# A change to a kernel

A Trainium2 kernel in raw Bass. Each change is traced through the code before it is run; then its result is given, and at the end why.

## The inputs

From the reference program:

~~~python
D_MODEL = 1024
BATCH = 1
SEQ = 1024
DEPTH = 1
DEC_BATCH = 1
DEC_SEQ = 256
PAST_LEN = 128
D_MIX = D_MODEL
D_CONV = D_MIX // 2
D_FOURIER = D_MIX - D_CONV
CONV_HEADS = 8
FOURIER_GROUPS = 8
FOURIER_GROUP_DIM = D_FOURIER // FOURIER_GROUPS
CONV_WIDTH = 3
CONV_PAD = (CONV_WIDTH - 1) // 2
D_IN = 3 * D_CONV + D_FOURIER
N_EXPERTS = 16
CAPACITY_FACTOR = 2
D_FF = 2816
EPS = 1e-6
kernel_name = "hybrid_conv_fourier_ec_encoder"
_drawn_inputs = setup_inputs
def setup_inputs(seed: int = 0) -> dict:
    key = jax.random.key(seed)
    ks = jax.random.split(key, 16)
    f32 = jnp.float32
    nrm = lambda k, shape, scale: jax.random.normal(k, shape, f32) * scale
    gain = lambda k, shape: 1.0 + 0.02 * jax.random.normal(k, shape, f32)
    return {
        "x_prompt": jax.random.normal(ks[0], (BATCH, SEQ, D_MODEL), f32),
        "x_sample": jax.random.normal(ks[1], (DEC_BATCH, DEC_SEQ, D_MODEL), f32),
        "norm_mix": gain(ks[2], (DEPTH, D_MODEL)),
        "w_in": nrm(ks[3], (DEPTH, D_MODEL, D_IN), D_MODEL ** -0.5),
        "conv_w": nrm(ks[4], (DEPTH, CONV_WIDTH, D_CONV), CONV_WIDTH ** -0.5),
        "g_conv": gain(ks[5], (DEPTH, D_CONV)),
        "g_fourier": gain(ks[6], (DEPTH, D_FOURIER)),
        "w_out": nrm(ks[7], (DEPTH, D_MIX, D_MODEL), D_MIX ** -0.5),
        "norm_ffn": gain(ks[8], (DEPTH, D_MODEL)),
        "w_router": nrm(ks[9], (DEPTH, D_MODEL, N_EXPERTS), D_MODEL ** -0.5),
        "w_gate": nrm(ks[10], (DEPTH, N_EXPERTS, D_MODEL, D_FF), D_MODEL ** -0.5),
        "w_up": nrm(ks[11], (DEPTH, N_EXPERTS, D_MODEL, D_FF), D_MODEL ** -0.5),
        "w_down": nrm(ks[12], (DEPTH, N_EXPERTS, D_FF, D_MODEL), D_FF ** -0.5),
        "norm_final": gain(ks[13], (D_MODEL,)),
    }
def setup_inputs(seed=0):
    import zlib
    import numpy as np
    out = dict(_drawn_inputs(seed))
    spreads = {}
    factors = {'g_conv': 4.461, 'g_fourier': 4.509, 'norm_ffn': 5.091, 'norm_final': 2.739}
    for name, (base, spread) in spreads.items():
        noise = np.random.default_rng([zlib.crc32(name.encode()), seed]).standard_normal(out[name].shape)
        drawn = base * np.exp(spread * noise) if base else spread * noise
        out[name] = __import__('jax').numpy.asarray(drawn.astype(out[name].dtype))
    for name, factor in factors.items():
        out[name] = (out[name] * factor).astype(out[name].dtype)
    return out
~~~

## The kernel

This version passes the check below. Parts that the changes do not touch are left out, as marked.

~~~python
from contextlib import ExitStack
import concourse.bass as bass
import numpy as np
from concourse import mybir
F32 = mybir.dt.float32
F32R = mybir.dt.float32r
U32 = mybir.dt.uint32
ALU = mybir.AluOpType
ACT = mybir.ActivationFunctionType
AX_X = mybir.AxisListType.X
P = 128
D = 1024
SEQ, DEC = 1024, 256
T = SEQ + DEC
# ... lines 15 to 19 left out
E = 16
F = 2816
FB = F // P
HID = 4 * P
NC = F // HID + 1
INS = 4 * NC - 2
CAP, CAPS = 2 * SEQ // E, 2 * DEC // E
C = CAP + CAPS
UNITS = INS + FB // 2
FW = 2 * P
KH = KD // 2
LASTS = [1 + 4 * c for c in range(NC)]
BATCH = ((0, 1), (2, 3), (4, 5))
NB = len(BATCH)
DOWNS = (INS + 6, UNITS - 1)
ENDS = [LASTS[b[-1]] for b in BATCH] + list(DOWNS)
LAST_ENDS = ENDS[:NB] + [INS + 4, UNITS - 1]
TURNS = [min(n for n in range(len(ENDS)) if ENDS[n] > LASTS[c]) for c in range(NC)]
SAMPLE = NC + len(DOWNS)
UNIT = 2 * D
QS = P // CAPS
DQ = D // QS
RAW = 11
SPL = 3
EPS = 1e-6
HE = SEQ // 4 + 2
HO = SEQ // 4
SE = DEC // 4 + 2
SO = DEC // 4
LARGE = 2 * HE + 2 * HO
SMALL = 2 * SE + 2 * SO
HB = SEQ // 4 // P
BIG = HB * LARGE + HE
FOLDS = 7
AB_T = T
HALF = SEQ // 2
FX = 7
ROWS_STOP = {1: (0, 1, 2)}
SQUARES = {8: 0, 10: 1, 12: 2}
ROWS_UNIT = {INS + 1: (3,), INS + 2: (4,), INS + 3: (5,), INS + 6: (6,), INS + 7: (7, 8), INS + 8: (9,)}
GROUPS = ((0, 4), (4, 8), (8, TILES))
# ... lines 61 to 67 stand in the diff
RING = 3
ENDS0 = [RAW - 2] + ENDS[1:]
PIECE = (((0, 0, P), (1, 0, P), (2, 0, 2 * P)), ((3, P, P), (4, 0, P), (5, 0, P), (6, P, P)), ((7, P, P), (8, 0, 2 * P)), ((9, 0, 2 * P),))
PIECES = len(PIECE)
WIDE = [sum(w for _, _, w in p) for p in PIECE]
WAVE = (((0, P, 2 * P), (3 * P, 4 * P)), ((5 * P, 6 * P), (7 * P, 8 * P)))
WAVE_S = 9 * P
WAVES_AT = (0, 2, 3)
def slot_of(i):
    return (i + RAW - EARLY) % RAW
def build(nc, x, norm_mix, w_in, conv_w, g_conv, g_fourier, w_out, norm_ffn, w_router, w_gate, w_up, w_down,
          norm_final, dft_d, dft_s, out):
    acc = nc.dram_tensor("acc_dram", (T, D), F32).ap()
    xn_d = nc.dram_tensor("xn_dram", (T, D), F32).ap()
    x_t = x.rearrange("(t p) d -> t p d", p=P)
    acc_q = acc.rearrange("t (q d) -> (t q) d", q=QS)
    acc_t = acc.rearrange("(t p) d -> t p d", p=P)
    xn_t = xn_d.rearrange("(t p) d -> t p d", p=P)
    xn_q = xn_d.rearrange("t (q d) -> (t q) d", q=QS)
    out_t = out.rearrange("(t p) d -> t p d", p=P)
    out_q = out.rearrange("t (q d) -> (t q) d", q=QS)
    win_v = w_in[0].rearrange("(k p) e -> p k e", p=P)
    wout_v = w_out[0].rearrange("(k p) d -> k p d", p=P)
    gate_v = w_gate[0].rearrange("e (k p) f -> e p k f", p=P)
    up_v = w_up[0].rearrange("e (k p) f -> e p k f", p=P)
    down_v = w_down[0].rearrange("e (b p) d -> e p b d", p=P)
    with ExitStack() as ctx:
        base = 16512
        def at(name, offset, shape, dt=F32):
            return nc.alloc_sbuf_tensor_at(name, shape, dt, offset=base + offset)
        def sem(name):
            return ctx.enter_context(nc.semaphore(name))
        KB = 1024
# ... lines 101 to 121 left out
        hTs = [at(f"hTs{n}", o * KB + 256, [P, KH, DEC]) for n, o in enumerate((193, 202))]
        piece = [at(f"piece{n}", (181 + 4 * n) * KB, [P, KD, P]) for n in range(RING)]
        us = [at(f"us{n}", o * KB + 256, [P, DEC]) for n, o in enumerate((197, 198, 200))]
        tcs = at("tcs", 199 * KB + 256, [P, DEC])
        sqs = at("sqs", 201 * KB + 256, [P, DEC])
        vs = at("vs", 117 * KB, [P, DEC + 2])
        qcs = at("qcs", 118 * KB + 256, [P, DEC])
        sums = at("sums", 198 * KB + 256, [P, SEQ])
        fold = at("fold", 90 * KB, [P, T])
        tmp = at("tmp", 195 * KB + 512, [P, T // 2])
        tab_h = at("tab_h", 80 * KB, [P, BIG], F32R)
        tab_l = at("tab_l", 164 * KB, [P, BIG], F32R)
        tsm = at("tsm", 190 * KB + 512, [P, 2, SMALL], F32R)
        qcp = at("qcp", 192 * KB + 768, [P, HE + HO + SE + SO])
        qf = at("qf", 164 * KB, [P, T])
        sqf = at("sqf", 169 * KB, [P, T])
        woc_h = at("woc_h", 100 * KB, [P, JH, D], F32R)
        woc_l = [at(f"woc_l{k}", (164 + 4 * k) * KB, [P, D], F32R) for k in range(JH)]
        woc_raw = at("woc_raw", 164 * KB, [P, JH, D])
        wof_raw = [at(f"wof_raw{k}", o * KB, [P, D]) for k, o in enumerate((148, 156, 48, 36))]
        wof_h = at("wof_h", 0, [P, JH, D], F32R)
        wof_l = [at(f"wof_l{k}", o * KB, [P, D], F32R) for k, o in enumerate((40, 44, 48, 36))]
        ysh = [at(f"ysh{n}", o * KB, [P, KD, P], F32R) for n, o in enumerate((140, 20))]
        ysl = [at(f"ysl{n}", o * KB, [P, KD, P], F32R) for n, o in enumerate((144, 16))]
        xr = [at(f"xr{n}", o * KB, [P, D]) for n, o in enumerate((52, 64))]
        xn = at("xn", 56 * KB, [P, 2, D])
        xnT = [at(f"xnT{n}", o * KB, [P, KD, P]) for n, o in enumerate((24, 28, 32, 76, 91, 95))]
        gffn = at("gffn", 68 * KB, [P, D])
        x1t = at("x1t", 160 * KB, [P, D])
        lgT = [at(f"lgT{n}", o * KB, [P, P]) for n, o in enumerate((75, 104))]
        aff = at("aff", 72 * KB, [P, 3, TILES, E])
        A0 = at("A0", 149 * KB, [E, HALF])
        A1 = at("A1", 151 * KB, [E, HALF])
        v0 = at("v0", 153 * KB, [E, CAP])
        v1 = at("v1", 153 * KB + 512, [E, CAP])
        i0 = at("i0", 154 * KB, [E, CAP], U32)
        i1 = at("i1", 154 * KB + 512, [E, CAP], U32)
        i0f = at("i0f", 155 * KB, [E, CAP])
        i1f = at("i1f", 155 * KB + 512, [E, CAP])
        keep = at("keep", 156 * KB, [E, CAP])
# ... lines 162 to 175 stand in the diff
        g = at("g", 48 * KB, [P, FB * GB], F32R)
        gs = at("gs", 72 * KB, [P, FB, CAPS])
        xT = at("xT", 76 * KB, [P, 2, KD, P], F32R)
        xTs = at("xTs", 84 * KB, [P, KD, CAPS])
        xg = at("xg", 86 * KB, [P, D])
        xgs = at("xgs", 90 * KB, [P, DQ])
        yP = at("yP", 94 * KB, [P, D])
        yS = at("yS", 98 * KB, [P, DQ])
        pv = at("pv", 110 * KB, [P, 3, HID])
        sv = at("sv", 108 * KB, [P, HID])
        svs = at("svs", 205 * KB, [P, 2, P])
        pvs = at("pvs", 75 * KB, [P, 2, P])
        fx = [at(f"fx{n}", o * KB, [P, D]) for n, o in enumerate((86, 90, 94, 86, 90, 94, 181, 185, 189, 193))]
        gfinq = at("gfinq", 98 * KB, [P, DQ])
        accP = at("accP", 99 * KB, [P, D])
        accS = at("accS", 103 * KB, [P, DQ])
        fj = at("fj", 99 * KB, [P, D])
        gfin = at("gfin", 104 * KB, [P, D])
        same = at("same", 206 * KB, [P, P])
        M0 = 116 * KB + 256
        M1 = 206 * KB + 512
        ident = at("ident", M1, [P, P])
        gmix = at("gmix", M1 + 512, [P, KD])
        gm2 = at("gm2", M1 + 544, [P, KD])
        cw = at("cw", M1 + 576, [P, 3, JH])
        ones = at("ones", M1 + 640, [P, 2])
        eps = at("eps", M1 + 1312, [P, 1])
        rt2 = at("rt2", M1 + 1344, [P, 2])
        ss = at("ss", M1 + 672, [P, 4])
        rr = at("rr", M1 + 704, [P, 4])
        rn = at("rn", M1 + 736, [P, 2, TILES])
        rm = at("rm", M1 + 832, [P, 2, TILES])
        idxT = at("idxT", M1 + 928, [P, 48], U32)
        gateT = at("gateT", M1 + 1120, [P, 48])
        wr = at("wr", 74 * KB, [P, KD, CAPS])
        gidx = at("gidx", M0, [P, 2], U32)
        sidx = at("sidx", M0 + 32, [P, 2], U32)
# ... lines 213 to 220 left out
        qidxT = at("qidxT", M0 + 384, [P, E], U32)
        ps = ctx.enter_context(nc.psum_tensor("ps", [P, 8, 512], F32))
        psf = ps[:, :, :].rearrange("p b n -> p (b n)")
        def bank(b, n=1):
# ... lines 225 to 290 left out
        lg_ps = sem("lg_ps")
# ... lines 292 to 301 left out
        lists_ps = sem("lists_ps")
        listed = sem("listed")
# ... lines 304 to 307 left out
        raw_in = [sem(f"raw_in{s}") for s in range(RAW)]
        sh_ok = sem("sh_ok")
# ... lines 310 to 347 left out
        frt_ok = sem("frt_ok")
        fr_ok = sem("fr_ok")
        fo_ok = sem("fo_ok")
        def turned_home(t):
            return t % 4 if t < PT else t - PT + 4
        def sample_ops(j):
            return 2 + (5 + 6 * (j - 1) if j else 0)
        def first_block(c):
            return 4 * c - 2 if c else 0
        def blocks(c):
            return 4 if c else 2
        def first_unit(c):
            return LASTS[c - 1] + 1 if c else 0
        def chunk_of(i):
            return (i + 2) // 4
        def up_bank(c):
            if c == 0:
                return bank(3)[:, 0:FW]
            return bank((0, 4)[c % 2])
        def gate_bank(c):
            if c == 0:
                return bank(3)[:, FW:2 * FW]
            return bank((1, 5)[c % 2])
        def turned(c):
            return bank((3, 7)[c % 2])[:, 0:blocks(c) * P].rearrange("p (b n) -> p b n", b=blocks(c))
        def turned_s(b):
            return bank(3 if b == NB - 1 else 6)
        def batch_blocks(b):
            first = first_block(BATCH[b][0])
            return first, sum(blocks(c) for c in BATCH[b])
        def three(eng, o, a_h, a_l, b_h, b_l, first, last):
            eng.matmul(o, a_h, b_h, start=first, stop=False, skip_group_check=True)
# ... lines 380 to 386 stand in the diff
            def load_win(n):
                if n < JH:
                    col = 3 * DH + n * P
                else:
                    j, q = divmod(n - JH, 3)
                    col = (1, 2, 0)[q] * DH + j * P
                sp.dma_start(win_raw[:, n % 2, :, :], win_v[:, :, col:col + P]).then_inc(win_in[n % 2], 16)
            for t in range(2):
                sp.dma_start(xt[:, t, :], x_t[t]).then_inc(raw_in[t], 16)
            sp.dma_start(gmix[:, :], norm_mix[0].rearrange("(k p) -> p k", p=P), allow_slow_non_contiguous=True).then_inc(gmix_in, 16)
            load_win(0)
            for t in range(2, 5):
                sp.dma_start(xt[:, t, :], x_t[t]).then_inc(raw_in[t], 16)
            load_win(1)
            for t in range(5, TILES):
                sp.dma_start(xt[:, t, :], x_t[t]).then_inc(raw_in[t], 16)
            sp.dma_start(gm2[:, 0:JH], g_conv[0].rearrange("(k p) -> p k", p=P), allow_slow_non_contiguous=True).then_inc(const_in, 16)
            sp.dma_start(gm2[:, JH:KD], g_fourier[0].rearrange("(k p) -> p k", p=P), allow_slow_non_contiguous=True).then_inc(const_in, 16)
            for i in range(3):
                sp.dma_start(cw[:, i, :], conv_w[0, i].rearrange("(k p) -> p k", p=P), allow_slow_non_contiguous=True).then_inc(const_in, 16)
            for n in range(2, PROJ):
                sp.wait_ge(winl_ok, n - 1)
                load_win(n)
                if n == 12:
                    sp.wait_ge(nrm_ps, 1)
                    for k in range(JH):
                        sp.dma_start(woc_raw[:, k, :], wout_v[k]).then_inc(woc_in, 16)
            def load_piece(m):
                j, q = divmod(m, 3)
                col = (1, 2, 0)[q] * DH + j * P
                sp.dma_start(piece[m % RING][:, :, :], win_v[:, :, col:col + P]).then_inc(piece_in[m % RING], 16)
            sp.wait_ge(u_done, PROJ - 1)
# ... lines 419 to 426 left out
            def load_unit(e, i):
                if i < INS:
                    c = chunk_of(i)
                    w, kn = blocks(c) * P, KD // blocks(c)
                    fs = slice(first_block(c) * P, first_block(c) * P + w)
                    r = i - first_unit(c)
                    ks = slice(r * kn, (r + 1) * kn)
                    dst = unit_at(e, i).rearrange("p (k f) -> p k f", k=kn)
                    sp.dma_start(dst[:, :, 0:w], up_v[e, :, ks, fs]).then_inc(raw_in[slot_of(i)], 16)
                    sp.dma_start(dst[:, :, w:2 * w], gate_v[e, :, ks, fs]).then_inc(raw_in[slot_of(i)], 16)
                else:
                    j = i - INS
                    src = down_v[e, :, 2 * j:2 * j + 2, :]
                    dst = raw[:, slot_of(i), :].rearrange("p (b d) -> p b d", b=2)
                    sp.dma_start(dst, src).then_inc(raw_in[slot_of(i)], 16)
# ... lines 442 to 457 left out
            for m in range(RING, SBLK):
                sp.wait_ge(u_done, PROJ + 1 + m - RING + 1)
                load_piece(m)
            sp.wait_ge(u_done, PROJ + 1 + SBLK)
            load_unit(0, 0)
            load_unit(0, 1)
            sp.wait_ge(nrm_ps, 3)
            sp.wait_ge(ysl_ok, 2 * PT + 2)
            for i in range(2, 5):
                load_unit(0, i)
            sp.wait_ge(oc_done, PT + 1)
            load_unit(0, 5)
            load_unit(0, 6)
            sp.wait_ge(routed, 1)
            load_unit(0, 7)
            sp.wait_ge(x2_ok, PT + 2)
            sp.dma_start(acc_t[PT], xr[0][:, :]).then_inc(acc_out[0], 16)
            sp.wait_ge(x1_ok, TILES + 1)
            sp.wait_ge(oc_done, PT + 2)
            load_unit(0, 8)
            load_unit(0, 9)
            load_unit(0, 10)
            sp.wait_ge(xn_ok, PT + 3)
            sp.dma_start(xn_t[PT], xn[:, 0, :]).then_inc(xn_out[0], 16)
            sp.wait_ge(x2_ok, PT + 3)
            sp.dma_start(acc_t[PT + 1], xr[1][:, :]).then_inc(acc_out[1], 16)
            sp.wait_ge(xn_ok, PT + 4)
            sp.dma_start(xn_t[PT + 1], xn[:, 1, :]).then_inc(xn_out[1], 16)
            def released(i):
                if i < INS:
                    return chunk_of(i) + 1
# ... lines 489 to 495 stand in the diff
                for i in range(UNITS):
                    if i < RAW:
                        sp.wait_ge(pe_s, e * SAMPLE + (released(i - RAW + UNITS) - SAMPLE))
                    else:
                        sp.wait_ge(pe_s, e * SAMPLE + released(i - RAW))
                    load_unit(e, i)
            for s in range(4):
                sp.wait_ge(f_out[s], 16 * STORE.count(s))
            sp.wait_ge(z_out, 32)
        @block.gpsimd
        def _(pool):
            for s, n in ((of_done, 2), (x1_ok, 1), (x2_ok, 1), (xn_ok, 2), (nT_ps, 2),
                         (acc_out[0], 16), (acc_out[1], 16), (xn_out[0], 16), (xn_out[1], 16),
                         (yS_ok, 1)):
                pool.sem_inc(s, n)
            pool.memset(ident[:, :], 0.0).then_inc(ident_ok, 1)
            pool.memset(ones[:, :], 1.0).then_inc(ident_ok, 1)
            pool.memset(eps[:, :], EPS).then_inc(ident_ok, 1)
            pool.wait_ge(ident_ok, 3)
            pool.affine_select(out=ident[:, :], in_=ident[:, :], compare_op=ALU.not_equal, fill=1.0, base=0,
                               pattern=[[-1, P]], channel_multiplier=1).then_inc(ident_ok, 1)
            sv_ = dft_s.rearrange("h p n -> p h n")
            pool.wait_ge(xs_ok, 7)
            pool.dma_start(dd[:, :, :], dft_d.rearrange("p (h n) -> p h n", h=2)).then_inc(dd_in, 16)
            pool.dma_start(tab_h[:, :], sv_[:, 0, 0:BIG]).then_inc(tab_in, 16)
            pool.dma_start(tab_l[:, :], sv_[:, 1, 0:BIG]).then_inc(tab_in, 16)
            pool.dma_start(tsm[:, :, :], sv_[:, :, BIG:]).then_inc(tab_in, 16)
            def folds_of(j):
                H1, Q1 = SEQ // 2, SEQ // 4
                half_ = sums[:, :].rearrange("p (h s) -> p h s", h=2)
                quarter = fold[:, 0:SEQ].rearrange("p (q m) -> p q m", q=4)
# ... lines 527 to 571 left out
            pool.memset(wr[:, :, E:CAPS], 0.0).then_inc(wr_ok, 1)
# ... lines 573 to 579 left out
            pool.memset(vs[:, DEC + 1:DEC + 2], 0.0).then_inc(ps_ok, 1)
            for j in range(JH):
# ... lines 582 to 584 left out
                pool.tensor_tensor(vs[:, 1:DEC + 1], us[0][:, :], us[1][:, :], ALU.mult).then_inc(ps_ok, 1)
# ... lines 586 to 613 left out
                                        bass.IndirectOffsetOnAxis(gidx[:, 0:1], 0)).then_inc(xg_in[0], 16)
                pool.indirect_dma_start(xgs[:, :], None, xn_q,
                                        bass.IndirectOffsetOnAxis(gidx[:, 1:2], 0)).then_inc(xg_in[1], 16)
            def scatter(e, first=False):
                if not first:
                    pool.wait_ge(added[0], e * 16)
                    pool.wait_ge(added[1], e * 16)
                pool.tensor_copy(sidx[:, 0:1], idxT[:, bass.ds(e, 1)]).then_inc(cg_ok, 1)
                pool.tensor_copy(sidx[:, 1:2], qidxT[:, bass.ds(e, 1)]).then_inc(cg_ok, 1)
                pool.tensor_copy(cgate[:, 0:1], gateT[:, bass.ds(e, 1)]).then_inc(cg_ok, 1)
                pool.tensor_copy(cgate[:, 1:2], gateT[:, bass.ds(e + 32, 1)]).then_inc(cg_ok, 1)
                pool.wait_ge(cg_ok, e * 4 + 4)
                pool.wait_ge(yP_ok, e + 1)
                pool.sem_inc(lone, 1)
                pool.indirect_dma_start(acc, bass.IndirectOffsetOnAxis(sidx[:, 0:1], 0), yP[:, :], None,
                                        compute_op=ALU.add).then_inc(added[0], 16)
                pool.wait_ge(yS_ok, e + 2)
                pool.sem_inc(lone, 1)
                pool.indirect_dma_start(acc_q, bass.IndirectOffsetOnAxis(sidx[:, 1:2], 0), yS[:, :], None,
                                        compute_op=ALU.add).then_inc(added[1], 16)
            pool.wait_ge(listed, 1)
            for s in range(2):
                pool.wait_ge(xn_out[s], 16 * (PT // 2 + 1))
            pool.wait_ge(ysl_ok, 2 * PT + 4)
            pool.indirect_dma_start(xg[:, :], None, xn_d[0:SEQ, :],
                                    bass.IndirectOffsetOnAxis(idxT[:, 0:1], 0)).then_inc(xg_in[0], 16)
            pool.sem_inc(asked, 1)
            first_sum(PT + 1, 1)
            pool.wait_ge(listed, 2)
            for s in range(2):
                pool.wait_ge(xn_out[s], 16 * (TILES // 2 + 1))
                pool.wait_ge(acc_out[s], 16 * (TILES // 2 + 1))
# ... lines 646 to 652 stand in the diff
                gather(e + 1, e + 1)
                scatter(e)
            def load_rows(t):
                pool.dma_start(fx[t][:, :], acc_t[t]).then_inc(f_in[HOME[t]], 16)
            def store_rows(t):
                pool.wait_ge(fo_ok, t + 1)
                pool.dma_start(out_t[t], fx[t][:, :]).then_inc(f_out[STORE[t]], 16)
            pool.wait_ge(added[0], (E - 1) * 16)
            pool.wait_ge(added[1], (E - 1) * 16)
            pool.tensor_copy(sidx[:, 0:1], idxT[:, E - 1:E]).then_inc(cg_ok, 1)
            pool.tensor_copy(sidx[:, 1:2], qidxT[:, E - 1:E]).then_inc(cg_ok, 1)
            pool.tensor_copy(cgate[:, 0:1], gateT[:, E - 1:E]).then_inc(cg_ok, 1)
            pool.tensor_copy(cgate[:, 1:2], gateT[:, E + 31:E + 32]).then_inc(cg_ok, 1)
            pool.dma_start(gfin[:, :], norm_final.partition_broadcast(P)).then_inc(gfin_in, 16)
            for q in range(QS):
                pool.dma_start(gfinq[q * CAPS:(q + 1) * CAPS, :],
                               norm_final[q * DQ:(q + 1) * DQ].partition_broadcast(CAPS)).then_inc(gfin_in, 16)
            pool.wait_ge(xg_ps, E)
            pool.wait_ge(xgs_ps, E)
            for t in range(3):
                load_rows(t)
            pool.wait_ge(sh_ok, (E - 1) * UNITS + INS)
            for t in range(3):
                store_rows(t)
            pool.wait_ge(pe_unit, (E - 1) * UNITS + INS)
            for t in range(3, 6):
                pool.wait_ge(f_out[HOME[t]], 16)
                load_rows(t)
            pool.wait_ge(cg_ok, E * 4)
            pool.wait_ge(fs_ok, 3)
            pool.indirect_dma_start(accP[:, :], None, acc,
                                    bass.IndirectOffsetOnAxis(sidx[:, 0:1], 0)).then_inc(acc_in, 16)
# ... lines 685 to 699 left out
        def _(act):
# ... lines 701 to 734 left out
            def halves(j):
# ... lines 736 to 740 left out
                act.activation(tmp[:, SEQ // 2:T // 2], u[:, SEQ + DEC // 2:T], ACT.Copy).then_inc(tmp_ok, 1)
# ... lines 742 to 827 left out
            def turned_rows(t):
                act.wait_ge(nT_ps, t + 3)
                if 3 < t < PT:
                    act.wait_ge(lg_ps, t // 4)
                act.activation(xnT[turned_home(t)][:, :, :], bank(4 if t < PT else 6, 2).rearrange("p (k t) -> p k t", k=KD), ACT.Copy).then_inc(nT_ok, 1)
            def group_logits(n):
                act.wait_ge(lg_ps, n + 1)
# ... lines 835 to 839 left out
            def group_rows(n):
                act.wait_ge(aT_ps, n + 1)
                act.activation((A0, A1, A2)[n][:, :], bank(7)[0:E, 0:(HALF, HALF, DEC)[n]], ACT.Copy).then_inc(A_ok, 1)
# ... lines 843 to 879 left out
            def sample_copy(m):
# ... lines 881 to 884 left out
                act.activation(us[q][:, :], bank(m % 2)[:, 0:DEC], ACT.Copy).then_inc(uc_ok, 1)
            def sample_taps(j):
                act.wait_ge(ps_ok, sample_ops(j) + 1)
                for i, dst in enumerate((tcs, us[0], us[1])):
                    act.activation(dst[:, :], vs[:, i:i + DEC], ACT.Copy, scale=cw[:, i, j:j + 1]).then_inc(t_ok, 1)
# ... lines 890 to 920 left out
            def split_hi(e, i):
                act.wait_ge(raw_in[slot_of(i)], e * 80 + ((32, 64, 80)[i // RAW] + 16 * (slot_of(i) < TILES)))
                if isinstance(e, int) and e == 0 and i < SPL:
# ... lines 924 to 926 left out
                else:
                    act.wait_ge(pe_unit, e * UNITS + (i - SPL + 1))
                act.activation(spl_h[:, i % SPL, :], unit_at(e, i), ACT.Copy).then_inc(sh_ok, 1)
            def gathered_hi(n, first=0):
                act.wait_ge(xg_ps, n)
                act.activation(xT[:, 0, first:, :], bank(4, 2)[:, first * P:].rearrange("p (k c) -> p k c", k=KD - first),
                               ACT.Copy).then_inc(xTh_ok, 1)
            def gathered_quarters(n):
                act.wait_ge(xgs_ps, n)
                act.activation(xTs[:, :, :].rearrange("p (q h) c -> p h q c", q=QS),
                               bank(2)[:, 0:2 * P].rearrange("p (h q c) -> p h q c", h=2, q=QS), ACT.Copy).then_inc(xTs_ok, 1)
            def silu_p(e, c):
                act.wait_ge(pe_unit, e * UNITS + (LASTS[c] + 1))
# ... lines 940 to 954 left out
            def product_s(e, b):
                f, w = batch_blocks(b)
                act.wait_ge(sT_ok, e * NB + (b + 1))
                act.activation(gs[:, f:f + w, :], turned_s(b)[:, 0:w * CAPS].rearrange("p (b n) -> p b n", b=w),
# ... lines 959 to 971 left out
            def expert(e, last):
                first = isinstance(e, int) and e == 0
                ends = ENDS0 if first else LAST_ENDS if last else ENDS
                for i in range(UNITS):
                    if i in LASTS:
                        silu_p(e, LASTS.index(i))
                    if first and i == 1:
                        turned_rows(PT + 1)
                    if first and i == 3:
                        group_exp(2)
                    if first and i == 4:
                        group_rows(2)
                    if i == UNITS - 1 and not last:
                        act.wait_ge(pe_unit, e * UNITS + UNITS)
# ... lines 986 to 988 left out
                    if first and RAW + 1 <= n <= ends[0] + SPL:
                        pass
                    elif n < UNITS:
                        split_hi(e, n)
                    elif not last:
                        split_hi(e + 1, n - UNITS)
                    if last and i in SQUARES:
                        row_squares(SQUARES[i])
                    if first and i == 0:
                        turned_rows(PT)
                    if first and i == 2:
                        group_logits(2)
                    if first and i == ends[0]:
# ... lines 1002 to 1004 left out
                        gathered_quarters(1)
                    if i in ends:
# ... lines 1007 to 1015 left out
                        if first and b == 0:
                            split_hi(e, RAW + 1)
                        if b < NB:
                            silu_s(e, b)
                        if b == NB and not last:
                            gathered_hi(e + 2)
                            gathered_quarters(e + 2)
# ... lines 1023 to 1026 left out
                    if i == UNITS - 1 and not last:
# ... lines 1028 to 1050 left out
        def _(dve):
# ... lines 1052 to 1086 left out
            def sums_of(j):
# ... lines 1088 to 1092 left out
                H1, H2 = SEQ // 2, DEC // 2
# ... lines 1094 to 1115 left out
            def short_waves(j):
# ... lines 1117 to 1120 left out
                H = DEC // 4
                dve.tensor_tensor(ysm[:, 0:DEC // 2 + 1:2], b[:, 0:H + 1], qcp[:, o:o + H + 1], ALU.subtract).then_inc(yf_ok, 1)
                dve.tensor_tensor(ysm[:, DEC - 2:DEC // 2:-2], b[:, 1:H], qcp[:, o + 1:o + H], ALU.add).then_inc(yf_ok, 1)
                o, b = o + SE, b[:, 2 * SE:]
                dve.tensor_tensor(ysm[:, 1:DEC // 2:2], b[:, 0:H], qcp[:, o:o + H], ALU.subtract).then_inc(yf_ok, 1)
                dve.tensor_tensor(ysm[:, DEC - 1:DEC // 2:-2], b[:, 0:H], qcp[:, o:o + H], ALU.add).then_inc(yf_ok, 1)
# ... lines 1127 to 1209 left out
            def top(h, first, count):
                A, v, idx = ((A0, v0, i0), (A1, v1, i1), (A2, v2, i2))[h]
                dve.wait_ge(A_ok, h + 1)
                for r in range(first, first + count):
# ... lines 1214 to 1219 left out
                    if r < (CAP, CAP, CAPS)[h] // 8 - 1:
# ... lines 1221 to 1280 left out
            dve.wait_ge(top_ok[0], CAP // 8 * 3 - 1)
# ... lines 1282 to 1286 left out
            dve.wait_ge(top_ok[1], CAP // 8 * 3 - 1)
            back = slice(CAP - 1, None, -1)
# ... lines 1289 to 1304 left out
            def sample_lists():
                dve.wait_ge(top_ok[2], CAPS // 8 * 3 - 1)
                dve.tensor_scalar(i2f[:, :], i2[:, :], float(QS), None, ALU.mult).then_inc(cast_ok, 1)
                dve.tensor_copy(svals[:, :].rearrange("p (q c) -> p q c", q=QS),
                                v2[:, :].unsqueeze(1).broadcast_to([E, QS, CAPS])).then_inc(pick_ok, 1)
                dve.wait_ge(cast_ok, 3)
                for q in range(QS):
                    dve.tensor_scalar(qidxf[:, q * CAPS:(q + 1) * CAPS], i2f[:, :], float(QS * SEQ + q), None,
                                      ALU.add).then_inc(pick_ok, 1)
            def sample_turned():
                dve.wait_ge(lists_ps, 3)
                dve.tensor_copy(qidxT[:, :], bank(6)[:, 2 * E:3 * E]).then_inc(listed, 1)
                dve.tensor_copy(gateT[:, 32:32 + E], bank(6)[:, 3 * E:4 * E]).then_inc(routed, 1)
            def split_lo(e, i):
                dve.wait_ge(sh_ok, e * UNITS + (i + 1))
                dve.tensor_tensor(spl_l[:, (i + 2) % SPL, :], unit_at(e, i), spl_h[:, i % SPL, :].bitcast(F32),
                                  ALU.subtract).then_inc(sl_ok, 1)
            def gathered_lo(n, first=0):
                dve.wait_ge(xTh_ok, n)
                dve.tensor_tensor(xT[:, 1, first:, :], bank(4, 2)[:, first * P:].rearrange("p (k c) -> p k c", k=KD - first),
                                  xT[:, 0, first:, :].bitcast(F32), ALU.subtract).then_inc(xTl_ok, 1)
# ... lines 1326 to 1343 left out
                dve.tensor_tensor(gb[:, :, 0:P], turned(c), gb.bitcast(F32)[:, :, P:2 * P], ALU.subtract).then_inc(gl_ok, 1)
            def row_scale(t):
                if t == 0:
                    dve.wait_ge(gfin_in, 16 * (1 + QS))
                dve.wait_ge(frt_ok, t + 1)
                dve.reciprocal(frr[:, t:t + 1], fss[:, TILES + t:TILES + t + 1]).then_inc(fr_ok, 1)
                dve.wait_ge(fr_ok, t + 1)
                dve.scalar_tensor_tensor(out=fx[t][:, :], in0=fx[t][:, :], scalar=frr[:, t:t + 1], in1=gfin[:, :],
                                         op0=ALU.mult, op1=ALU.mult).then_inc(fo_ok, 1)
            def adder():
                dve.tensor_tensor(same[:, 0:CAPS], ident[:, 0:CAPS], ident[:, CAPS:2 * CAPS], ALU.add).then_inc(same_ok, 1)
                for q in range(2, QS):
                    dve.wait_ge(same_ok, q - 1)
                    dve.tensor_tensor(same[:, 0:CAPS], same[:, 0:CAPS], ident[:, q * CAPS:(q + 1) * CAPS], ALU.add).then_inc(same_ok, 1)
                dve.wait_ge(same_ok, QS - 1)
                for q in range(1, QS):
                    dve.tensor_copy(same[:, q * CAPS:(q + 1) * CAPS], same[:, 0:CAPS]).then_inc(same_ok, 1)
            def expert(e, last):
                first = isinstance(e, int) and e == 0
                ends = ENDS0 if first else LAST_ENDS if last else ENDS
                for i in range(UNITS):
                    if i in LASTS:
                        product(e, LASTS.index(i))
                    n = i + SPL
                    if first and i == 0:
                        normed(PT + 1, 1)
                    if first and i == 3:
                        group_logits(2)
                        group_shift(2)
                        group_share(2)
                    if first and i == 4:
                        top(2, 0, 2)
# ... lines 1376 to 1389 stand in the diff
                            if TURNS[c] == b:
                                product_lo(e, c)
                        if last:
                            for t in ROWS_STOP.get(b, ()):
                                row_scale(t)
                        if first and b == 0:
                            split_lo(e, RAW + 1)
                        if b < NB:
                            product_s(e, b)
                        if b == NB and not last:
                            gathered_lo(e + 2)
                    if last:
                        if i == 0:
                            adder()
                        for t in ROWS_UNIT.get(i, ()):
                            row_scale(t)
            dve.memset(pvs[:, 0, :], 0.0).then_inc(pS_ok, 1)
            dve.wait_ge(asked, 1)
            split_lo(0, 0)
            sample_sum(PT, 0)
            split_lo(0, 1)
            dve.wait_ge(xTh_half, 1)
            dve.tensor_tensor(xT[:, 1, 0:KH, :], bank(4).rearrange("p (k c) -> p k c", k=KH),
                              xT[:, 0, 0:KH, :].bitcast(F32), ALU.subtract).then_inc(xTl_half, 1)
            gathered_lo(1, KH)
            normed(PT, 0)
            sample_sum(PT + 1, 1)
            split_lo(0, 2)
            expert(0, False)
            with nc.Fori(1, E - 1, engines=(dve.engine,), hint_back_edge=True) as e:
                expert(e, False)
            expert(E - 1, True)
            for k, (ps_, rows_, gain) in enumerate(((bank(0, 2), accP, gfin), (bank(6)[:, 0:DQ], accS, gfinq))):
                if k == 0:
                    dve.wait_ge(pe_unit, E * UNITS)
# ... lines 1425 to 1436 left out
        def _(pe):
# ... lines 1438 to 1458 left out
            def project_ahead(n, t0, t1, tiles, turns):
                u = bank(3 * n, 3)
                pe.wait_ge(hTh_ok, tiles)
                for i, (w, h) in enumerate(((win_h, hT_h), (win_l, hT_h), (win_h, hT_l))):
# ... lines 1463 to 1468 left out
                    for k in range(KD):
                        last = pe.matmul(u[:, t0:t1], w[:, n, k, :], h[:, k, t0:t1], start=(k == 0 and i == 0),
                                         stop=(k == KD - 1 and i == 2), skip_group_check=True)
                        if (i, k) in turns:
                            if turns[i, k] == 2:
                                idle_turns(12, 2)
# ... lines 1475 to 1523 left out
            def idle_turns(count, at_bank=0):
                for _ in range(count):
                    pe.transpose(bank(at_bank)[:, 0:P], ident[:, :], ident[:, :])
            pe.wait_ge(ident_ok, 4)
            idle_turns(24)
            for t in range(2):
                turn_x(t)
            idle_turns(7)
# ... lines 1532 to 1534 left out
            idle_turns(12, 2)
# ... lines 1536 to 1578 left out
            def router(n):
# ... lines 1580 to 1584 left out
                for k in range(KD):
                    for t in range(a, b):
                        q = t - a
                        last = pe.matmul(bank((6, 6, 2)[n])[q * CAPS:(q + 1) * CAPS, 0:P], wr[:, k, :], xnT[turned_home(t)][:, k, :],
                                         start=k == 0, stop=k == KD - 1, skip_group_check=True)
                last.then_inc(lg_ps, 1)
# ... lines 1591 to 1617 left out
            def sample_block(m, after):
# ... lines 1619 to 1623 left out
                for k in range(KD):
                    last = pe.matmul(bank(m % 2)[:, 0:DEC], piece[m % RING][:, k, :], hTs[k // KH][:, k % KH, :],
# ... lines 1626 to 1658 left out
            def gathered(n):
                pe.wait_ge(xg_in[0], n * 16)
                for k in range(KD):
                    last = pe.transpose(bank(4, 2)[:, k * P:(k + 1) * P], xg[:, k * P:(k + 1) * P], ident[:, :])
                    if k == KH - 1 and isinstance(n, int) and n == 1:
                        last.then_inc(xg_half, 1)
                last.then_inc(xg_ps, 1)
            def gathered_quarters(n):
                pe.wait_ge(xg_in[1], n * 16)
                for h in range(2):
                    last = pe.transpose(bank(2)[:, h * P:(h + 1) * P], xgs[:, h * P:(h + 1) * P], ident[:, :])
                last.then_inc(xgs_ps, 1)
# ... lines 1671 to 1700 left out
            def sample_in(e, c, n):
                w, kn = blocks(c) * P, KD // blocks(c)
                for k in range(KD):
                    i = first_unit(c) + k // kn
                    u = unit_at(e, i)[:, (k % kn) * 2 * w:(k % kn + 1) * 2 * w]
                    for q in range(QS):
                        o = bank(2)[q * CAPS:(q + 1) * CAPS, n * FW:(n + 1) * FW]
                        if c == 0:
                            o, v_ = o[:, 0:P], u[:, q * P:(q + 1) * P]
                        else:
                            v_ = u.rearrange("p (m f) -> p m f", m=2)[:, :, q * P:(q + 1) * P]
                        last = pe.matmul(o, xTs[:, k, :], v_, start=k == 0, stop=k == KD - 1, skip_group_check=True)
                last.then_inc(pe_s, 1)
            def sample_down(e, first, end):
                for i in range(first, end + 1):
                    for b in range(2):
                        f = 2 * (i - INS) + b
                        for q in range(QS):
                            last = pe.matmul(bank(6)[q * CAPS:(q + 1) * CAPS, 0:DQ], gs[:, f, :],
                                             raw[:, slot_of(i), b * D + q * DQ:b * D + (q + 1) * DQ],
                                             start=f == 0, stop=f == FB - 1, skip_group_check=True)
                last.then_inc(pe_s, 1)
            def turn(e, c):
                pe.wait_ge(p_ok, e * NC + (c + 1))
                if c or not (isinstance(e, int) and e == 0):
                    pe.wait_ge(gl_ok, e * NC + max(c - 1, 0))
                for b in range(blocks(c)):
                    last = pe.transpose(turned(c)[:, b, :], pv[:, c % 3, b * P:(b + 1) * P], ident[:, :])
                last.then_inc(pT_ok, 1)
            def turn_s(e, b):
                pe.wait_ge(pS_ok, e * (NB + 1) + (b + 3))
                if b or not (isinstance(e, int) and e == 0):
                    pe.wait_ge(gs_ok, e * NB + b)
                o = 0
                for n, c in enumerate(BATCH[b]):
                    last = pe.transpose(turned_s(b)[:, o:o + P], pvs[:, n, :], ident[:, :])
                    o += blocks(c) * CAPS
                last.then_inc(sT_ok, 1)
            def expert(e, last_expert):
                later = not (isinstance(e, int) and e == 0)
# ... lines 1741 to 1747 stand in the diff
                    if i == 1 and not later:
                        pe.wait_ge(xTl_ok, 1)
                    if i == 0 and later:
                        pe.wait_ge(xTl_ok, e + 1)
                        if later:
                            pe.wait_ge(gs_ok, e * NB)
                    if i == first_unit(2) and later:
                        pe.wait_ge(yP_ok, e)
                    if i < INS:
                        prompt_in(e, i)
                    else:
                        f = 2 * (i - INS) + 1
                        pe.wait_ge(gl_ok, e * NC + (min(c for c in range(NC) if first_block(c) + blocks(c) > f) + 1))
                        prompt_down(e, i)
                    if not later:
                        if i < 2:
                            rows_turned(PT + i)
                        if i == 2:
                            router(2)
                        if i == 3:
# ... lines 1768 to 1779 stand in the diff
                    if b == 1 and later:
                        pe.wait_ge(yS_ok, e + 1)
                    if 0 < b <= NB:
                        turn_s(e, b - 1)
# ... lines 1784 to 1791 stand in the diff
                        for n, c in enumerate(BATCH[b]):
                            sample_in(e, c, n)
                    else:
                        first = INS if b == NB else ends[b - 1] + 1
                        f = 2 * (i - INS) + 1
                        pe.wait_ge(gs_ok, e * NB + (min(n for n in range(NB) if sum(batch_blocks(n)) > f) + 1))
                        sample_down(e, first, i)
            pe.wait_ge(ysl_ok, 2 * PT + 1)
            pe.wait_ge(x2_ok, PT + 1)
            half(0, 1, of_done, 2)
            pe.wait_ge(ps_ok, sample_ops(JH - 1) + 6)
            pe.wait_ge(A_ok, 2)
            norm_sums_sample()
            pe.wait_ge(ysl_ok, 2 * PT + 2)
            pe.wait_ge(nT_ok, PT)
            half(1, 1, of_done, 4)
            pe.wait_ge(oc_ok, PT + 1)
            pe.wait_ge(ysl_ok, 2 * PT + 3)
            half(0, 0, oc_done, 2, {1: lambda: list_turned(idxf, 4, 6, 0, True), 3: lambda: list_turned(vals, 5, 7, 1, True)})
            pe.wait_ge(ysl_ok, 2 * PT + 4)
            pe.wait_ge(uc_ok, JH + SBLK)
            half(1, 0, oc_done, 0, {3: turn_first})
            expert(0, False)
            with nc.Fori(1, E - 1, engines=(pe.engine,), hint_back_edge=True) as e:
                expert(e, False)
            expert(E - 1, True)
            pe.wait_ge(same_ok, 2 * QS - 2)
            pe.wait_ge(z_sq, 2)
            pe.matmul(bank(7)[:, 0:1], same[:, :], zss[:, 1:2], start=True, stop=True).then_inc(z_ps, 1)
def split12(a):
    a = a.astype(np.float32)
# ... lines 1823 to 1825 left out
def tables():
# ... lines 1827 to 1846 left out
    dft_s = np.stack(split12(np.concatenate([large, middle, along(DEC, DEC // 2)], axis=1)))
# ... lines 1848 to 1850 left out
def kernel(**inputs):
# ... lines 1852 to 1855 left out
    named = {"x": np.concatenate([np.asarray(inputs["x_prompt"]).reshape(SEQ, D), np.asarray(inputs["x_sample"]).reshape(DEC, D)])}
# ... lines 1857 to 1867 left out
    return y[0:SEQ].reshape(1, SEQ, D), y[SEQ:T].reshape(1, DEC, D)
~~~

## The check

Each version is built for the chip and then run in the instruction-level simulator with its race detector on. The run must end, and the outputs must be finite and agree with the reference within bounds. A version can fail by a data race, a semaphore race, a deadlock, NaN or inf, wrong values, a read of memory that it has not written, or a refusal by the build. The simulator fills memory that was never written with NaN and refuses most reads of bytes that still belong to an earlier tile.

## Change 1, to the kernel above

~~~diff
--- before.py
+++ after.py
@@ -61,7 +61,7 @@
 HOME = (0, 1, 2, 0, 1, 2, 3, 4, 5, 6)
 STORE = (0, 1, 2, 0, 1, 2, 0, 0, 3, 3)
 EARLY = 3
-IDLE = {7: 0, 8: 20, RAW + 1: 0}
+IDLE = {8: 20}
 PROJ = 4 * JH
 PT = SEQ // P
 SBLK = 3 * JH
@@ -162,14 +162,15 @@
         gap = at("gap", 156 * KB + 512, [E, CAP])
         vals = at("vals", 157 * KB, [E, CAP])
         idxf = at("idxf", 157 * KB + 512, [E, CAP])
-        A2 = at("A2", 100 * KB, [E, DEC])
-        v2 = at("v2", 101 * KB, [E, CAPS])
-        i2 = at("i2", 101 * KB + 128, [E, CAPS], U32)
-        i2f = at("i2f", 101 * KB + 256, [E, CAPS])
-        svals = at("svals", 102 * KB, [E, CAP])
-        qidxf = at("qidxf", 103 * KB, [E, CAP])
+        A2 = at("A2", 105 * KB, [E, DEC])
+        v2 = at("v2", 106 * KB, [E, CAPS])
+        i2 = at("i2", 106 * KB + 128, [E, CAPS], U32)
+        i2f = at("i2f", 106 * KB + 256, [E, CAPS])
+        svals = at("svals", 107 * KB, [E, CAP])
+        qidxf = at("qidxf", 107 * KB + 512, [E, CAP])
         raw = at("raw", 117 * KB, [P, RAW, UNIT])
         spare = at("spare", 64 * KB, [P, UNIT])
+        spare2 = at("spare2", 94 * KB, [P, UNIT])
         spl_h = at("spl_h", 0, [P, SPL, UNIT], F32R)
         spl_l = at("spl_l", 24 * KB, [P, SPL, UNIT], F32R)
         GB = 2 * P
@@ -380,7 +381,7 @@
             eng.matmul(o, a_h, b_l, start=False, stop=False, skip_group_check=True)
             return eng.matmul(o, a_l, b_h, start=False, stop=last, skip_group_check=True)
         def unit_at(e, i):
-            return spare[:, :] if isinstance(e, int) and e == 0 and i == RAW else raw[:, slot_of(i), :]
+            return (spare, spare2)[i - RAW][:, :] if isinstance(e, int) and e == 0 and RAW <= i < RAW + 2 else raw[:, slot_of(i), :]
         block = ctx.enter_context(nc.Block())
         @block.sync
         def _(sp):
@@ -489,7 +490,9 @@
                 return NC + min(n for n in range(len(DOWNS)) if DOWNS[n] >= i) + 1
             sp.wait_ge(acc_out[1], 16 * (TILES // 2 + 1))
             load_unit(0, RAW)
-            for i in range(RAW + 1, UNITS):
+            sp.wait_ge(lg_ps, 3)
+            load_unit(0, RAW + 1)
+            for i in range(RAW + 2, UNITS):
                 sp.wait_ge(pe_s, released(i - RAW))
                 load_unit(0, i)
             with nc.Fori(1, E, engines=(sp.engine,), hint_back_edge=True) as e:
@@ -646,7 +649,7 @@
             pool.indirect_dma_start(xgs[:, :], None, xn_q,
                                     bass.IndirectOffsetOnAxis(qidxT[:, 0:1], 0)).then_inc(xg_in[1], 16)
             pool.wait_ge(routed, 2)
-            pool.wait_ge(sh_ok, RAW + 2)
+            pool.wait_ge(sh_ok, RAW + 3)
             gather(1, 1)
             scatter(0, True)
             with nc.Fori(1, E - 1, engines=(pool.engine,), hint_back_edge=True) as e:
@@ -1376,14 +1379,14 @@
                     if first and i == 5:
                         top(2, 2, 2)
                         sample_lists()
+                    if first and i == 6:
+                        sample_turned()
                     if first and RAW + 1 <= n <= ends[0] + SPL:
                         pass
                     elif n < UNITS:
                         split_lo(e, n)
                     elif not last:
                         split_lo(e + 1, n - UNITS)
-                    if first and i == 7:
-                        sample_turned()
                     if i in ends:
                         b = ends.index(i)
                         for c in range(NC):
@@ -1741,7 +1744,7 @@
                 ends = LAST_ENDS if last_expert else ENDS if later else ENDS0
                 for i in range(UNITS):
                     if not later and i in IDLE:
-                        idle_turns(IDLE[i], 6 if i < RAW else 7)
+                        idle_turns(IDLE[i], 7)
                     pe.wait_ge(sl_ok, e * UNITS + (i + 1))
                     if i == 0 and not later:
                         pe.wait_ge(xTl_half, 1)
@@ -1768,12 +1771,14 @@
                             logits_turned(2)
                         if i == 4:
                             group_turned(2)
-                        if i == 8:
+                        if i == 7:
                             list_turned(qidxf, 10, 6, 2, False)
                             list_turned(svals, 10, 6, 3, True)
                     if i not in ends:
                         continue
                     b = ends.index(i)
+                    if b == 0 and not later:
+                        gathered_quarters(1)
                     for c in range(NC):
                         if TURNS[c] == b:
                             turn(e, c)
@@ -1784,8 +1789,6 @@
                     if b == NB and not last_expert:
                         gathered(e + 2)
                         gathered_quarters(e + 2)
-                    if b == 0 and not later:
-                        gathered_quarters(1)
                     if b == 0:
                         pe.wait_ge(xTs_ok, e + 1)
                     if b < NB:
~~~

### Trace

1. Hunks in order.
- `IDLE` loses its two zero-count entries and keeps `{8: 20}`.
- A2, v2, i2, i2f, svals and qidxf move from 100..103.5 KB to 105..108 KB. A new `spare2` stands at 94 KB.
- `unit_at` sends units 11 and 12 of expert 0 to spare and spare2.
- SP waits `lg_ps` 3, loads unit 12, and its loop starts at 13.
- Pool waits `sh_ok` 14 instead of 13 before `gather(1, 1)`.
- DVE runs `sample_turned()` at i=6 before its split, instead of at i=7 after it.
- PE idle turns go to bank 7. `list_turned` for the sample moves from i=8 to i=7.
- PE `gathered_quarters(1)` moves ahead of `turn` at b=0.

2. Numbers. FB=22, NC=6, INS=22, UNITS=33, LASTS=[1,5,9,13,17,21], ENDS0=[9,13,21,28,32], CAPS=32. UNIT is 2048 fp32, so 8 KB. spare2 covers 94..102 KB. `slot_of(12)` = 20 % 11 = 9, the slot of unit 1.

3. Who else owns 94..102 KB? The overlaps printed are fold (90..95), woc_h (100..116), xnT[4] (91..95), xnT[5] (95..99), yP, yS, gfinq, accP, fj and fx[2], fx[5]. `turned_home(8)`=4 and `turned_home(9)`=5, so xnT[4] and xnT[5] hold the sample rows. Their reader is `router(2)` on PE at i=2, whose last matmul does `then_inc(lg_ps, 1)`. SP waits `lg_ps` 3 before the DMA. Does 3 mean `router(2)`? ACT's `group_logits(n)` waits `lg_ps, n + 1`, and router increments once per call, so yes. The Trainium skill's TensorE page says matmuls start and complete in program order, so every earlier read of xnT and of woc_h (`half(.., 0)`, before `expert(0)`) has ended too. ACT's writes of xnT precede the router's reads through nT_ok. Lines 101 to 121 are left out, so early owners of 99..100 KB cannot be listed; all printed neighbours are closed.

4. Who overwrites spare2 while unit 12 is live? Its readers are ACT `split_hi(0,12)`, DVE `split_lo(0,12)`, and PE `sample_in(0,3,1)` at i=13, which reads units 10..13 through `unit_at`. yP and yS are written only after down units: yP needs the unit-32 sums, yS a later sample_down. PE gets there after i=13, and unit 12's products waited for sl_ok 13. `gather(1, 1)` writes xg 86..90 and xgs 90..91, below 94. The accP, gfinq and fx loads stand after the expert E-2 waits. Closed.

5. Do all readers and the writer agree on the name? `load_unit` for i<INS uses `unit_at(e, i)`, as do split_hi, split_lo and sample_in. `sample_down` uses raw only for i ≥ 22. In the Fori, e is not an int, so raw[slot] is used, and SP loads the same. `(spare, spare2)[i - RAW]` gets index 0 or 1 only. Unit 12 keeps its width: chunk 3, w=512, kn=2, so 2·1024 elements.

6. raw_in[9] counts. xt tile 9 gives 16, unit 1 gives 32 more (48), unit 12 gives 80. `split_hi(0,1)` waits 32+16=48; `split_hi(0,12)` waits 64+16=80. Can unit 12's increments meet the wait for 48? Unit 12 issues after lg_ps 3, which follows PE's `sl_ok` 3 at i=2. That follows sh_ok 3, which ACT reached after its wait for unit 1. Ordered. Unit 23, also slot 9, waits `released(12)` = chunk_of(12)+1 = 4, reached at i=13 after unit 12's wait for 80. Ordered as well, and raw slot 9 was last read for chunk 0, pe_s 1.

7. SP progress. Before lg_ps 3 it has issued units 0..11 and all acc/xn stores. PE needs sl_ok 3 and the sample rows for i≤2; none depend on unit 12. Unit 13 waits released(2)=2, reached at the end of i=9. `split_hi(0,12)` still sits in ACT's b==0 block and waits pe_unit 10; PE increments that with unit 9. Units 13.. follow in order, and the last, unit 32, waits released(21)=6, reached at i=21. No cycle.

8. Pool wait of 14. The 14th sh_ok is unit 13's split at ACT i=10: it needs pe_unit 11 and raw_in[10], the latter behind pe_s 2. pe_s 2 needs xTs_ok 1, hence the xgs gather of expert 0. Does Pool issue that after the wait? It stands above `pool.wait_ge(routed, 2)`, so no. What needs gather(1)? PE at i=28. Unit 13's split does not depend on it. Closed.

9. DVE and PE around the list. DVE at i=5 runs `sample_lists()` and split_lo(8); at i=6 it waits `lists_ps` 3 before split_lo(9). PE reaches list_turned after unit 7, needing sl_ok 8, given by DVE at i=4. list_turned waits pick count 10, given by sample_lists at DVE i=5. Could unit 6 or 7 need a product from DVE at i≥6? Chunk 2 uses banks 0 and 1, and chunk 1's product is at DVE i=5, ahead. Of PE, ACT's `split_hi(8)` needs pe_unit 6 only. PE's unit 9 needs sl_ok 10, which comes after sample_turned returns. Progress holds; the body of prompt_in is left out, but any wait there on an earlier chunk is satisfied by work placed before DVE i=6.

10. Bank 6. list_turned writes columns 32..63, and DVE reads them in sample_turned. The old idle turns at i=8 into bank 6 would now race with that read, since the PSUM page gives any two engines in one bank and quadrant as a collision. The change sends them to bank 7. The next PE write to bank 6 is turn_s(0) at i=13, after pS_ok 3 from later DVE work, past the read.

11. Bank 7 at PE i=8. Who may still read it? ACT `group_rows(2)` reads `bank(7)[0:E, ...]` and gives A_ok 3; top(2) waits it, top_ok[2] gates sample_lists, and PE's list_turned waits its picks at i=7. So the read ends before the idle turns. turned_rows(9) reads banks 6 and 7 and precedes router(2). turned(1) uses bank 7 first at i=13, by PE itself. The old program had those turns in bank 6, so this was the one new PSUM target.

12. gathered_quarters(1) before turn(0). It waits xg_in[1] 16 and writes bank 2; turn(0) writes bank 3. Router(2)'s bank 2 output was read on the way to the lists that the gather needs. The gather waits `listed` 2, which comes from sample_turned at DVE i=6, behind PE i=7, earlier than PE i=9. ACT already takes gathered_quarters(1) ahead of its `i in ends` work, so nothing on ACT must see turn(0) first. sample_in into bank 2 still waits xTs_ok 1. No cycle.

13. Moved list buffers: A2 105..106, v2, i2 and i2f in 106..106.375, svals 107..107.5, qidxf 107.5..108. lgT[1] ends at 104.5, sv starts at 108. woc_h is dead: A2 is written after aT_ps 3, a PE increment behind the halves. gfin (104..108) loads after 15 scatters. v2 and i2 sit apart with 128 bytes each for 32 words. spare2 at 94..102 would have hit the old A2 at 100 KB; the move clears it. Dropping the zero-count IDLE entries changes nothing.

14. Weighing. No fault is met. The riskiest new access is the early DMA of unit 12 into spare2 over xnT[4], xnT[5] and woc_h; `sp.wait_ge(lg_ps, 3)` closes it. Next is the idle write to bank 7, closed by the A_ok, top_ok, pick chain. What is left is the omitted allocation lines and prompt_in. The forecast is a pass.

Verdict before the run: it passes the check (chance of passing: 86 in 100).

### Result

The version passed the check. It also gave the right result on a Trainium2 chip.

## Why change 1 passed

A near version failed with a data race:

~~~text
PsumBankConflict: PSUM bank conflict (core 0): DVE READ(ps) and the earlier PE WRITE(ps) both use PSUM bank 6, partitions 0-31, and nothing orders them: the earlier instruction is PE instruction #2195 and engine DVE is only synchronized with PE instructions through #2176.
Prior Instruction I-5972 :  PE Matmult out=[dt.float32@ps_set+3072:[[4096, 128], [1, 128]]] in=[dt.float32@ident_176_set:[[128, 128], [1, 128]], dt.float32@ident_176_set:[[128, 128], [1, 128]]] start_tensor_calc=True stop_tensor_calc=True is_transpose=True tile_size=(128, 128) tile_position=(0, 0) 
[cut]
~~~

From that version to this one:

~~~diff
--- before.py
+++ after.py
@@ -62,5 +62,5 @@
 STORE = (0, 1, 2, 0, 1, 2, 0, 0, 3, 3)
 EARLY = 3
-IDLE = {7: 0, 8: 20, RAW + 1: 0}
+IDLE = {8: 20}
 PROJ = 4 * JH
 PT = SEQ // P
@@ -1745,5 +1745,5 @@
                 for i in range(UNITS):
                     if not later and i in IDLE:
-                        idle_turns(IDLE[i], 6 if i < RAW else 7)
+                        idle_turns(IDLE[i], 7)
                     pe.wait_ge(sl_ok, e * UNITS + (i + 1))
                     if i == 0 and not later:
~~~

The place that could most easily have broken is PSUM bank 6 around the sample lists. PE now runs `list_turned(..., 6, ...)` after unit 7. DVE then reads `bank(6)[:, 2 * E:3 * E]` and `bank(6)[:, 3 * E:4 * E]` in `sample_turned`. Its only printed wait is `dve.wait_ge(lists_ps, 3)`, which orders it after the lists but not before later PE work. The twenty idle turns stand at the top of PE i=8, before the `sl_ok` wait.

The line that keeps it right is `idle_turns(IDLE[i], 7)`. The near version had `6 if i < RAW else 7`, so i=8 wrote bank 6. Its message names an identity transpose at `ps_set+3072` (6·512, bank 6) and a DVE READ synchronized only through PE #2176. #2195 is 19 instructions later, so #2176 is likely the last list transpose and #2195 one of the idle turns.

In the kernel before the change, the idle turns at i=8 preceded `list_turned` on the same PE queue, and DVE's read came after both. The rule, two engines in one bank and quadrant need an order, is in the message and the Trainium skill's PSUM page. Bank 7 is free at i=8, because its ACT reader `group_rows(2)` is ahead of the picks that the lists wait for. Removing the zero-count `IDLE` entries is inert.

The trace in hindsight. The forecast was right. Step 10 decided it: it named the race of bank-6 idle turns with the read in `sample_turned`, exactly the near version's message, and step 11 closed bank 7 by the A_ok, top_ok and pick chain. Recounted: slot 9 takes 16+32=48, then 80; unit 12 sits in `spare2`, 94..102 KB; the moved lists fill 105..108 KB. Steps 3, 9 and 11 leaned on left-out lines: early owners of 99..100 KB, the body of prompt_in, and the waits inside `list_turned` and `top`. The pass settles these for the simulator, and the right result reported on the chip fits it.

To carry over. When a PE write that another engine reads is moved earlier, check each filler transpose that now follows it on the PE queue: if its bank is the one being read and no wait holds it back, give it a wait for that read, put it ahead of that write on the PE queue, or send it to another bank whose last reader is already ordered before it.
